# A change to a kernel

A Trainium2 kernel in Tile for eight cores. Each change is traced through the code before it is run; then its result is given, and at the end why.

## The inputs

From the reference program:

~~~python
D_MODEL = 1024
BATCH = 1
SEQ = 1024
DEPTH = 1
GRID_W = 64
CTX_LEN = 256
D_MIX = D_MODEL
D_SSM = D_MIX // 2
SSM_HEADDIM = 64
SSM_HEADS = D_SSM // SSM_HEADDIM
SSM_STATE = 128
SSM_GROUPS = 2
SSM_CONV = 5
SSD_CHUNK = 128
XBC_DIM = D_SSM + 2 * SSM_GROUPS * SSM_STATE
D_CONV = D_MIX - D_SSM
CONV_WIDTH = 31
IN_COLS = D_SSM + XBC_DIM + 2 * SSM_HEADS + 2 * D_CONV
PEER_HEADS = 8
PEER_KEY_DIM = 256
N_KEYS = 128
N_EXPERTS = N_KEYS * N_KEYS
PEER_TOPK = 16
PEER_BLOCK = 128
EPS = 1e-6
kernel_name = "hymba_ssd_conformer_peer_dit_layer"
_first_inputs = setup_float32
~~~

The reference program's inputs, by name, type and shape, before any split over the cores:

~~~text
x: bfloat16 [1, 1024, 1024]
c: bfloat16 [1, 1024]
ctx: bfloat16 [1, 256, 1024]
c_ctx: bfloat16 [1024]
ada_w: bfloat16 [1, 1024, 6144]
ada_b: bfloat16 [1, 6144]
norm1_w: bfloat16 [1, 1024]
norm2_w: bfloat16 [1, 1024]
w_in: bfloat16 [1, 1024, 2576]
ssm_conv_w: bfloat16 [1, 5, 1024]
ssm_conv_b: bfloat16 [1, 1024]
ssm_dt_bias: bfloat16 [1, 2, 8]
ssm_a_log: bfloat16 [1, 2, 8]
ssm_d: bfloat16 [1, 8]
ssm_norm_w: bfloat16 [1, 512]
cfm_conv_w: bfloat16 [1, 31, 512]
cfm_conv_b: bfloat16 [1, 512]
cfm_ln_w: bfloat16 [1, 512]
cfm_ln_b: bfloat16 [1, 512]
w_out: bfloat16 [1, 1024, 1024]
peer_wq: bfloat16 [1, 1024, 2048]
peer_subkeys: bfloat16 [1, 8, 2, 128, 128]
peer_u: bfloat16 [1, 16384, 1024]
peer_v: bfloat16 [1, 16384, 1024]
final_norm_w: bfloat16 [1024]
~~~

## The kernel

This version passes the check below. Parts that the changes do not touch are left out, as marked.

~~~python
import numpy as np
import ml_dtypes
import concourse.bass as bass
import concourse.tile as tile
from concourse import mybir
BF = mybir.dt.bfloat16
F32 = mybir.dt.float32
I32 = mybir.dt.int32
AF = mybir.ActivationFunctionType
OP = mybir.AluOpType
AX = mybir.AxisListType
RG = [list(range(8))]
CAND = [16 // (a + 1) for a in range(8)]
NC = 50
def input_shard_spec():
    ax = ("core_a", "core_b", "hbm")
    return {
        "peer_u": (None, ax, None),
        "peer_v": (None, ax, None),
    }
def _tables():
    i = np.arange(128)
# ... lines 23 to 45 left out
def kernel(tc, ins, outs):
    nc = tc.nc
    V, S, G, PE, SP = nc.vector, nc.scalar, nc.gpsimd, nc.tensor, nc.sync
    UNQ = nc.scalar
# ... lines 50 to 57 left out
    with es:
        C = es.enter_context(tc.sbuf_pool(name="const", bufs=1))
        PS = es.enter_context(tc.psum_pool(name="ps", bufs=1))
        P = es.enter_context(tc.sbuf_pool(name="persist", bufs=1))
        def bank(shape, dtype=F32, name="bank", tag="b"):
            return PS.tile(shape, dtype, name=name, tag=tag, bufs=4 if tag == "b" else 2)
        def mm(o, l, r, start, stop):
            PE.matmul(o, l, r, start=start, stop=stop)
        segs, cur = {}, [None, 0]
        def seg(name):
            ins_ = nc.cur_bb.bb.instructions
            if cur[0] is not None:
                segs.setdefault(cur[0], []).extend(ins_[cur[1]:])
            cur[0], cur[1] = name, len(ins_)
        def order(eng, *names, ready=False):
            et = eng.engine
            skip = () if ready else tc._collective_ready_signals
            ls = [[i for i in segs[n] if i.engine == et and i.name not in skip] for n in names]
            ls = [x for x in ls if x]
            for a, b in zip(ls, ls[1:]):
                for i in b:
                    for k in a:
                        tc.add_manual_dep(i, k.name, mybir.DependencyInfo(mybir.DependencyClass.NoSync, mybir.DependencyReason.DATA),
                                          reason="order")
        uid = [0]
        def rsqrt(s0, s1, r, eps):
            uid[0] += 1
            u = uid[0]
            v, y, t = (W.tile([128, 1], F32, name=f"r{c}{u}", tag=f"r{c}1") for c in "vyt")
            V.tensor_scalar(v[r], s0, s1, eps, OP.add, OP.add)
            V.tensor_scalar(y[r].bitcast(I32), v[r].bitcast(I32), -0.5, float(0x5F3759DF), OP.mult, OP.add)
            for _ in range(2):
                V.tensor_tensor(t[r], y[r], y[r], OP.mult)
                V.scalar_tensor_tensor(t[r], t[r], -0.5, v[r], OP.mult, OP.mult)
                V.scalar_tensor_tensor(y[r], t[r], 1.5, y[r], OP.add, OP.mult)
            return y
        cb = C.tile([128, 4, 128], BF, name="cb")
        ci = C.tile([128, 180], I32, name="ci")
        cc = C.tile([128, 16], F32, name="cc")
        ident, iota_b, mskF, mskB = cb[:, 0, :], cb[:, 1, :], cb[:, 2, :], cb[:, 3, :]
        xt = P.tile([128, 1024], BF, name="xt")
        skT = P.tile([128, 16, 128], BF, name="skT")
        xo = P.tile([128, 1024], F32, name="xo")
        g2b = P.tile([128, 1024], BF, name="g2b")
        fwb = P.tile([128, 1024], BF, name="fwb")
        h2T = P.tile([128, 8, 128], BF, name="h2T")
        uvb = P.tile([128, 16384], BF, name="uvb")
        big = P.tile([128, 24576], BF, name="big")
        t16 = P.tile([128, 8192], BF, name="t16")
# ... lines 107 to 117 left out
        M = mx.enter_context(tc.sbuf_pool(name="mixer", bufs=1))
        W = mx.enter_context(tc.sbuf_pool(name="work", bufs=2))
        xw = M.tile([128, 2, 512], BF, name="xw")
        xd = M.tile([128, 2, 512], BF, name="xd")
        ST = M.tile([128, 2, 8, 128], BF, name="ST")
        sc0 = M.tile([128, 128], BF, name="sc0")
        sN = M.tile([128, 128], BF, name="sN")
        sA = M.tile([128, 128], BF, name="sA")
        sB = M.tile([128, 128], BF, name="sB")
        sC = M.tile([17, 256], BF, name="sC")
        sH = M.tile([31, 256], BF, name="sH")
        sD = M.tile([16, 128], BF, name="sD")
        V.memset(sD[:], 0.0)
        act0 = M.tile([1, 2], F32, name="act0")
        V.memset(act0[:], 0.0)
        S.activation(act0[:, 1:2], act0[:, 0:1], AF.Tanh)
        xh = W.tile([4, 1024], BF, name="xh", tag="xn", bufs=2)
        rowb = xo[:].bitcast(BF)[0:1, 0:1728]
        srow = M.tile([1, 40], BF, name="srow")
        w_out = M.tile([128, 8, 1024], BF, name="w_out")
# ... lines 138 to 165 left out
        smT = C.tile([128, 50], F32, name="smT")
        ctT = C.tile([128, 18], F32, name="ctT")
        hp = tc.high_priority(offset=9000)
        hp.__enter__()
        pt = bank([128, 1024], BF)
        PE.transpose(pt[:, 0:18], sc0[0:18, :], cb[0:18, 0, 0:18])
        V.tensor_copy(ctT[:], pt[:, 0:18])
        th = W.tile([128, 16], F32, name="th_c")
        sc2 = C.tile([128, 2, 8], BF, name="sc2")
# ... lines 175 to 180 left out
        modm = C.tile([128, 2, 2], F32, name="modm")
        moda = C.tile([128, 8, 4], F32, name="moda")
# ... lines 183 to 195 left out
        pt = bank([128, 1024], BF)
        PE.transpose(pt[:, 0:12], sN[0:12, :], cb[0:12, 0, 0:12])
        n1T = C.tile([128, 12], F32, name="n1T")
        V.tensor_copy(n1T[:], pt[:, 0:12])
        def prs(o, ss, eps, V=V):
            p, n = o.shape
            v = W.tile([128, 2], F32, name="pv_", bufs=3)
            V.tensor_scalar(v[0:p, 0:n], ss, eps, None, OP.add)
            quake(o, v[0:p, 0:n], V)
        mh = C.tile([128, 2], F32, name="mh")
        G.memset(mh[:], -0.5)
        def grs(o, ss, eps):
            p, n = o.shape
            v = W.tile([128, 2], F32, name="pv_", bufs=3)
            G.tensor_scalar(v[0:p, 0:n], ss, eps, None, OP.add)
            G.tensor_tensor(o, v[0:p, 0:n], mh[0:p, 0:n], OP.pow)
        def quake(o, v, V=V):
            p, n = o.shape
            t = W.tile([128, 2], F32, name="pt_", bufs=3)[0:p, 0:n]
# ... lines 215 to 224 left out
        ssx = C.tile([128, 8], F32, name="ssx")
        rsx = C.tile([128, 8], F32, name="rsx")
        xn = W.tile([128, 1024], BF, name="xn", tag="xn", bufs=2)
        junk = W.tile([128, 1024], BF, name="junk", bufs=1)
# ... lines 229 to 236 left out
        for k in range(8):
            PE.transpose(pxs[k // 4][:, k % 4, :], xn[:, k * 128:(k + 1) * 128], ident)
        seg("sqh")
        junk = W.tile([128, 1024], BF, name="junk", bufs=1)
# ... lines 241 to 246 left out
        xnh = W.tile([4, 1024], BF, name="xnh", tag="xn", bufs=2)
# ... lines 248 to 251 left out
        for k in range(8):
            PE.transpose(ph[:, k, :], xnh[:, k * 128:(k + 1) * 128], cb[0:4, 0, 0:4])
        for q in range(2):
            junk = W.tile([128, 1024], BF, name="junk", bufs=1)
# ... lines 256 to 259 left out
        cvT = C.tile([128, 112], F32, name="cvT")
        pt = bank([128, 1024], BF, tag="v")
        PE.transpose(pt[:, 0:40], sB[0:40, :], cb[0:40, 0, 0:40])
        V.tensor_scalar(cvT[:, 0:40], pt[:, 0:40], 0.5, None, OP.mult)
        for j in range(8):
# ... lines 265 to 273 left out
        for j in range(2):
            PE.transpose(pt[:, j * 32:j * 32 + 31], sH[:, j * 128:(j + 1) * 128], cb[0:31, 0, 0:31])
        V.tensor_scalar(cvT[:, 40:102].rearrange("p (j k) -> p j k", j=2), pt[:, 0:64].rearrange("p (j k) -> p j k", j=2)[:, :, 0:31], 0.5, None, OP.mult)
        pt = bank([128, 1024], BF, tag="u")
        PE.transpose(pt[:, 0:10], sD[0:10, :], cb[0:10, 0, 0:10])
        V.tensor_scalar(cvT[:, 102:112], pt[:, 0:10], 0.5, None, OP.mult)
        dgc = M.tile([128, 2, 5, 128], BF, name="dgc")
        vvT = C.tile([128, 34], F32, name="vvT")
        pt = bank([128, 1024], BF, tag="u")
        for j in range(2):
            PE.transpose(pt[:, j * 32:j * 32 + 17], sC[:, j * 128:(j + 1) * 128], cb[0:17, 0, 0:17])
        V.tensor_scalar(vvT[:].rearrange("p (j k) -> p j k", j=2), pt[:, 0:64].rearrange("p (j k) -> p j k", j=2)[:, :, 0:17], 0.5, None, OP.mult)
        seg(None)
        hlf2 = C.tile([1, 128], BF, name="hlf2")
        one1 = C.tile([35, 128], BF, name="one1")
        hlf1 = C.tile([1, 128], BF, name="hlf1")
        V.memset(hlf1[:], 0.5)
        V.memset(one1[:], 1.0)
        cf = C.tile([128, 5, 128], F32, name="cf")
        triF, triB, sGT, sLT, ones32 = (cf[:, q, :] for q in range(5))
        neg = C.tile([128, 2, 128], BF, name="neg")
# ... lines 295 to 301 left out
        zp = M.tile([128, 2, 18, 64], BF, name="uva")
        V.memset(zp[:, :, 0], 0.0)
        V.memset(zp[:, :, 17], 0.0)
        uph = M.tile([128, 2, 2, 94], BF, name="uph")
        V.memset(uph[:], 0.0)
        xcT = M.tile([128, 2, 260], BF, name="xcT")
# ... lines 308 to 311 left out
        abc = C.tile([128, 16], F32, name="abc")
        dbc = C.tile([128, 8], F32, name="dbc")
# ... lines 314 to 318 left out
        ws1 = C.tile([128, 2, 8], F32, name="ws1")
# ... lines 320 to 330 left out
        uns = [W.tile([128, 1024], BF, name="un", bufs=3) for _ in range(3)]
        for un in uns:
# ... lines 333 to 347 left out
        def diags(dst, src, lo, hi, n):
            for o in range(lo, hi, n):
                m = min(n, hi - o)
                G.tensor_tensor(dst[:, o:o + m], ident.unsqueeze(1).to_broadcast([128, m, 128]),
                                src[:, o:o + m].unsqueeze(2).to_broadcast([128, m, 128]), OP.mult)
# ... lines 353 to 364 left out
        hT = M.tile([128, 8, 132], BF, name="hT")
# ... lines 366 to 371 left out
        hh = W.tile([128, 8, 4], F32, name="hh", bufs=1)
# ... lines 373 to 381 left out
        for q in range(2):
# ... lines 383 to 385 left out
            xc = W.tile([128, 1024], BF, name="xc", tag="xn", bufs=2)
# ... lines 387 to 389 left out
            for k in range(8):
                PE.transpose(pc[:, k, :], xc[:, k * 128:(k + 1) * 128], ident)
            seg(None)
            pcx.append(pc)
        seg(None)
        hp.__exit__(None, None, None)
        hp = tc.high_priority(offset=4000)
        hp.__enter__()
        g1b = M.tile([128, 1024], BF, name="g1b")
        modf = C.tile([128, 16], BF, name="modf")
# ... lines 400 to 402 left out
        def softplus(o, ps, n):
            ab_ = W.tile([128, 32], F32, name="spa")
            u = W.tile([128, 32], F32, name="spu")
            y = W.tile([128, 32], F32, name="spy")
            e = W.tile([128, 32], F32, name="spe")
            f = W.tile([128, 32], F32, name="spf")
# ... lines 409 to 425 left out
        xbT = M.tile([128, 8, 132], BF, name="xbT")
        for j0 in (0, 3, 6):
# ... lines 428 to 438 left out
            if j0 == 0:
                dt = C.tile([128, 16], F32, name="dt")
                ac = C.tile([128, 16], F32, name="ac")
# ... lines 442 to 447 left out
                acum = C.tile([128, 32], F32, name="acum")
                nac = C.tile([128, 16], F32, name="nac")
                V.tensor_copy(acum[:], pk[:, 0:32])
                V.tensor_scalar(nac[:], acum[:, 0:16], -1.0, None, OP.mult)
                stm = M.tile([128, 8, 132], BF, name="stm")
                ets = C.tile([128, 16], F32, name="ets")
                eac = C.tile([128, 16], F32, name="eac")
                wst = C.tile([128, 16], F32, name="wst")
                t3 = W.tile([128, 16], F32, name="t3", bufs=1)
# ... lines 457 to 461 left out
        def silu2(o, ps, n, tag="th512"):
            t = W.tile([128, 384 if tag == "thc" else 512], F32, name="ths", tag=tag, bufs=1 if tag == "thc" else 2)
            S.activation(t[:, 0:n], ps, AF.Tanh)
            V.scalar_tensor_tensor(o, t[:, 0:n], 1.0, ps, OP.add, OP.mult)
        def conv_t(src, j0, nj, t0, o):
            p = bank([128, 512], name="pcv")
            mm(p[:, 0:nj * 128], hlf1[:], rowb[:, j0 * 128:(j0 + nj) * 128], True, False)
            for j in range(nj):
                for k in range(5):
                    mm(p[:, j * 128:(j + 1) * 128], src[:, j0 + j, t0 + k:t0 + k + 128], dgx[:, j0 + j, k], False, j == nj - 1 and k == 4)
            silu2(o, p[:, 0:nj * 128], nj * 128)
        xs = M.tile([128, 512], BF, name="xs")
        Bn = M.tile([128, 256], BF, name="Bn")
        BCT = M.tile([128, 4, 128], BF, name="BCT")
        conv_t(xbT, 4, 2, 0, Bn[:])
        conv_t(xbT, 0, 4, 0, xs[:])
        def hb(ap):
            return ap.unsqueeze(2).to_broadcast([128, 8, 64])
# ... lines 480 to 494 left out
        sk = M.tile([128, 16, 128], BF, name="sk")
        rcv = M.tile([128, 8, 132], BF, name="rcv")
# ... lines 497 to 515 left out
        pt = bank([128, 1024], BF, tag="u")
        PE.transpose(pt[:, 0:20], sA[0:20, :], cb[0:20, 0, 0:20])
        V.tensor_copy(smT[:, 0:8], pt[:, 0:8])
        lnh = C.tile([128, 12], F32, name="lnh")
        V.tensor_scalar(lnh[:], pt[:, 8:20], 0.5, None, OP.mult)
        catT = M.tile([128, 8, 128], BF, name="catT")
# ... lines 522 to 536 left out
        dtc = C.tile([128, 2, 16], F32, name="dtc")
        acc = C.tile([128, 2, 16], F32, name="acc")
# ... lines 539 to 547 left out
        wsc = C.tile([128, 4, 8], F32, name="wsc")
        wc = C.tile([128, 4], F32, name="wc")
# ... lines 550 to 557 left out
        hp.__enter__()
        seg('ctx2')
        pxc = bank([128, 2, 256], name="pxc")
        for j, m in ((0, 128), (1, 64)):
# ... lines 562 to 572 left out
        xbc = M.tile([128, 2, 192], BF, name="xbc")
# ... lines 574 to 576 left out
        xwc = M.tile([128, 2, 2, 64], BF, name="xwc")
# ... lines 578 to 580 left out
        snd = M.tile([128, 8, 2, 64], BF, name="snd")
# ... lines 582 to 595 left out
        modn = C.tile([128, 4, 2], F32, name="modn")
        modb = C.tile([128, 8, 8], F32, name="modb")
        V.scalar_tensor_tensor(modn[:], par[:, 0:8].rearrange("p (i c) -> p i c", c=2), 0.5,
                               n1T[:, 8:12].unsqueeze(2).to_broadcast([128, 4, 2]), OP.mult, OP.add)
        seg("c1b")
        with tc.collective(replica_groups=RG, shared_outs=[modb[:]], sems=1, stream="c1b") as c1b:
            n1b = c1b.remote_dma_broadcast_einops(modb[:], modn[:].rearrange("p i c -> p (i c)"),
                                                  remote_sem=c1b.sems[0], repeat="R p f -> S p R f")
            c1b.wait_inc(c1b.sems[0], n1b, acquire=[modb[:]])
        seg(None)
        pga = bank([128, 512], name="pga", tag="u")
        pgb = bank([128, 512], name="pgb", tag="u")
        seg("glu")
        for pg, base in ((pgb, 512), (pga, 0)):
            for j in (2, 3, 0, 1):
                for k in range(8):
                    mm(pg[:, j * 128:(j + 1) * 128], w_g[:, k, base + j * 128:base + (j + 1) * 128], hT[:, k, 2:130], k == 0, k == 7)
        seg(None)
        thg = W.tile([128, 512], F32, name="thg", tag="thg", bufs=1)
        um = M.tile([128, 2, 128], BF, name="um")
        seg('um')
        S.activation(thg[:], pgb[:], AF.Tanh, scale=0.5)
        V.scalar_tensor_tensor(um[:].rearrange("p a t -> p (a t)"), thg[:, 256:512], 1.0, pga[:, 256:512], OP.add, OP.mult)
        seg(None)
        seg("c2")
        with tc.collective(replica_groups=RG, shared_outs=[zp[:]], sems=1, stream="c2") as c2:
            n2 = c2.remote_dma_broadcast_einops(zp[:, :, 1:17, :].rearrange("p k r c -> p k (r c)"), um[:],
                                                remote_sem=c2.sems[0], repeat="R p k t -> S p k (R t)")
            c2.wait_inc(c2.sems[0], n2, acquire=[zp[:]])
        seg(None)
        hp.__exit__(None, None, None)
        for j in range(2):
            V.scalar_tensor_tensor(uph[:, j, :, 15:79], thg[:, j * 128:(j + 1) * 128].rearrange("p (r c) -> p r c", c=64), 1.0,
                                   pga[:, j * 128:(j + 1) * 128].rearrange("p (r c) -> p r c", c=64), OP.add, OP.mult)
        seg("modf")
        modr = modb[:].rearrange("p r (i c) -> p (r i) c", c=2)
        V.tensor_copy(modf[:, 0:8], modr[:, 0:8, 0])
        V.tensor_copy(modf[:, 8:16], modr[:, 24:32, 0])
        seg(None)
        seg("g1b")
        for w, dst in ((0, g1b),):
            for q in range(2):
                p = bank([128, 512], name="pgb2", tag="u")
                for k in range(4):
                    mm(p[:, k * 128:(k + 1) * 128], modf[:, w + q * 4 + k:w + q * 4 + k + 1].to_broadcast([128, 128]), ident, True, True)
                S.copy(dst[:, q * 512:(q + 1) * 512], p[:])
        seg(None)
        G.tensor_copy(dgh[0:1, 40:62, 0], stm[0:1, 0, 0:22])
        seg("dgh2")
        diags(dgh, cvT[:, 40:102], 40, 62, 4)
        seg(None)
        order(G, "rwp", "dgh2")
        G.tensor_copy(dgv[0:1, 16:34, 0], dgh[0:1, 44:62, 0])
        diags(dgv, vvT[:], 16, 34, 4)
        hp = tc.high_priority(offset=3000)
        hp.__enter__()
        seg('rec')
        et = rcv[:, :, 128:132].bitcast(F32)
        for n in range(7):
            c = n
            V.scalar_tensor_tensor(snd[:, c + 1, 0], snd[:, c, 0], et[:, c, 0:1], rcv[:, c, 0:64], OP.mult, OP.add)
            c = 7 - n
            V.scalar_tensor_tensor(snd[:, c - 1, 1], snd[:, c, 1], et[:, c, 1:2], rcv[:, c, 64:128], OP.mult, OP.add)
        seg(None)
        hp.__exit__(None, None, None)
        sin = M.tile([128, 8, 2, 64], BF, name="sin")
        seg("c4")
        with tc.collective(replica_groups=RG, shared_outs=[sin[:]], sems=1, stream="c4") as c4:
            n4 = c4.remote_dma_broadcast_einops(sin[:].rearrange("p h d c -> p h (d c)"), snd[:].rearrange("p h d c -> p h (d c)"),
                                                remote_sem=c4.sems[0], rearrange="R p S f -> S p R f")
            c4.wait_inc(c4.sems[0], n4, acquire=[sin[:]])
        seg(None)
        seg('dgv')
        V.tensor_copy(dgv[0:1, 0:16, 0], stm[0:1, 0, 0:16])
        for n in range(16):
            V.tensor_scalar(dgv[:, n], ident, vvT[:, n:n + 1], None, OP.mult)
        seg(None)
        UT = [k3(u) for u in UTs]
        id2 = M.tile([128, 128], BF, name="id2")
        def put(e, un, eng, ident=ident):
            p = bank([128, 8, 128], BF, name="put", tag="u")
            for k in range(8):
                PE.transpose(p[:, k], un[:, k * 128:(k + 1) * 128], ident)
            (S.copy if eng == 0 else V.tensor_copy)(UT[e], p[:])
        def un_load(q, un, e):
            q.dma_start(un, ins["peer_u"][0, e * 128:(e + 1) * 128, :])
        seg("xd")
        for d in range(2):
            V.tensor_tensor(v3(xd[:, d]), v3(xs[:]), hb(dt[:, d * 8:d * 8 + 8]), OP.mult)
        seg("y0")
        y0 = fwb[:].bitcast(F32)
        V.tensor_tensor(v3(y0), v3(xs[:]), hb(dbc[:]), OP.mult)
        seg(None)
        for k in range(8):
            for q in range(2):
                i = k * 2 + q
                seg(("fold0" if i < 2 else "fold") if i < 4 else "vf%d" % ((i >= 7) + (i >= 12)))
                (G if i < 4 else V).tensor_tensor(w_out[:, k, q * 512:(q + 1) * 512], w_out[:, k, q * 512:(q + 1) * 512], g1b[:, q * 512:(q + 1) * 512], OP.mult)
        seg(None)
        hp = tc.high_priority(offset=2000)
        hp.__enter__()
        seg('pz')
        pz = bank([128, 512], name="pz")
        for k in range(8):
            mm(pz[:], hT[:, k, 2:130], w_z[:, k], k == 0, k == 7)
        thz = W.tile([128, 512], F32, name="thz", tag="th512")
        zs = M.tile([128, 512], BF, name="zs")
        S.activation(thz[:], pz[:], AF.Tanh, scale=0.5)
        V.scalar_tensor_tensor(zs[:], thz[:], 1.0, pz[:], OP.add, OP.mult)
        seg(None)
        seg('prb')
        for d in range(2):
            for q in range(2):
                p = bank([128, 4, 128], name="prb")
                mm(p[:], one1[32:35], rw[:, q * 4:q * 4 + 4, d * 128:(d + 1) * 128], True, False)
                mm(p[:], ident, neg[:, d].unsqueeze(1).to_broadcast([128, 4, 128]), False, True)
                for h in range(4):
                    c = d * 8 + q * 4 + h
                    S.activation(ST[:, d, q * 4 + h], p[:, h], AF.Exp, bias=nac[:, c:c + 1])
        V.memset(hlf2[:], 0.5)
        seg(None)
        seg('pbct')
        p = bank([128, 512], name="pbct")
        for j in range(4):
            o = p[:, j * 128:(j + 1) * 128]
            mm(o, rowb[:, (4 + j) * 128:(5 + j) * 128], hlf2[:], True, False)
            for k in range(5):
                mm(o, dgx[:, 4 + j, k], xbT[:, 4 + j, k:k + 128], False, k == 4)
        silu2(BCT[:].rearrange("p a b -> p (a b)"), p[:], 512)
        seg(None)
        seg('pbc')
        pbc = bank([128, 512], name="pbc")
        for g in range(2):
            mm(pbc[:, g * 128:(g + 1) * 128], BCT[:, g], BCT[:, 2 + g], True, True)
        BC = M.tile([128, 2, 128], BF, name="BC")
        S.copy(BC[:].rearrange("p g l -> p (g l)"), pbc[:, 0:256])
        for d in range(2):
            for q in range(2):
                V.tensor_tensor(ST[:, d, q * 4:q * 4 + 4], ST[:, d, q * 4:q * 4 + 4], BC[:, q].unsqueeze(1).to_broadcast([128, 4, 128]), OP.mult)
        seg(None)
        seg('pyd')
        ez = M.tile([128, 2, 512], BF, name="ez")
        for d in range(2):
            V.tensor_tensor(v3(ez[:, d]), v3(zs[:]), hb(eac[:, d * 8:d * 8 + 8]), OP.mult)
        pyd = bank([128, 512], name="pyd")
        for h in range(8):
            for d in range(2):
                mm(pyd[:, h * 64:(h + 1) * 64], ST[:, d, h], xd[:, d, h * 64:(h + 1) * 64], d == 0, d == 1)
        V.tensor_tensor(y0, y0, pyd[:], OP.add)
        V.tensor_tensor(y0, y0, zs[:], OP.mult)
        seg(None)
        hp.__exit__(None, None, None)
        lu = [big[:, 16384 + i * 1024:17408 + i * 1024] for i in range(8)]
        seg("lds")
        lv = big[:, 16384:24576].rearrange("p (e d) -> p e d", e=8)
        uv = ins["peer_u"][0].rearrange("(e p) d -> p e d", p=128)
        seg("lvg")
        V.tensor_copy(lv[0:1, 0:8:3, 0], snd[0:1, 0, 1, 0:3])
        seg("lv")
        SP.dma_start(lv[:, 0:3], uv[:, 3:6])
        SP.dma_start(lv[:, 3:8], uv[:, 11:16])
        seg("sk")
        SP.dma_start(sk[:], ins["peer_subkeys"][0].rearrange("h q k d -> k (h q) d"))
        seg("wq")
        for k in range(0, 8, 4):
            SP.dma_start(wq[:, k:k + 4], ins["peer_wq"][0].rearrange("(k p) c -> p k c", p=128)[:, k:k + 4])
        seg(None)
        with tc.high_priority(offset=4000):
            seg('poff')
            for d in range(2):
                po = bank([128, 512], name="poff")
                for g in range(2):
                    mm(po[:, g * 256:(g + 1) * 256], BCT[:, 2 + g], sin[:, g * 4:g * 4 + 4, d], g == 0, g == 1)
                yt = W.tile([128, 512], F32, name="yt", tag="th512")
                V.tensor_tensor(yt[:], po[:], ez[:, d], OP.mult)
                V.tensor_tensor(y0, y0, yt[:], OP.add)
            seg(None)
            seg('gn')
            gy = y0
            ssg = C.tile([128, 2], F32, name="ssg")
            rg = C.tile([128, 2], F32, name="rg")
            for g in range(2):
                junk = W.tile([128, 1024], BF, name="junk", bufs=1)
                S.activation(junk[:, 0:256], gy[:, g * 256:(g + 1) * 256], AF.Square, accum_out=ssg[:, g:g + 1])
            grs(rg[:], ssg[:], 1024e-6)
            gn = h2T[:].rearrange("p k t -> p (k t)")[:, 512:1024]
            for g in range(2):
                V.tensor_scalar(gn[:, g * 256:(g + 1) * 256], gy[:, g * 256:(g + 1) * 256], rg[:, g:g + 1], 32.0, OP.mult, OP.mult)
            seg(None)
            seg('pgt')
            pgt = bank([128, 4, 128], BF, name="pgt")
            for j in range(4):
                PE.transpose(pgt[:, j], gn[:, j * 128:(j + 1) * 128], ident)
            V.tensor_tensor(catT[:, 0:4], pgt[:], lnh[:, 8:12].unsqueeze(2).to_broadcast([128, 4, 128]), OP.mult)
            seg(None)
        pcf = bank([128, 512], name="pcf", tag="v")
        pch = bank([128, 2, 2, 64], name="pch", tag="v")
        for j in range(2):
            seg("pch%d" % j)
            for k in range(31):
                mm(pch[:, j], dgh[:, j * 31 + k], uph[:, j, :, k:k + 64], k == 0, k == 30)
        seg(None)
        seg('pcf')
        mm(pcf[:], one1[0:1], rowb[:, 1024:1536], True, False)
        cvh = M.tile([128, 256], BF, name="cvh")
        seg("cvh")
        V.tensor_copy(cvh[:], pch[:].rearrange("p a b c -> p (a b c)"))
        seg("pcf")
        for j in range(2):
            mm(pcf[:, j * 128:(j + 1) * 128], cvh[:, j * 128:(j + 1) * 128], ident, False, False)
        for j in range(2):
            for k in range(17):
                mm(pcf[:, 256 + j * 128:384 + j * 128], zp[:, j, k:k + 2, :], dgv[:, j * 17 + k], False, j == 1 and k == 16)
        seg(None)
        seg('ln')
        st = W.tile([128, 6], F32, name="bnst")
        mv = W.tile([128, 2], F32, name="mv")
        rl = W.tile([128, 1], F32, name="rl")
        seg("bn")
        V.bn_stats(st[:], pcf[:])
        V.bn_aggr(mv[:], st[:])
        seg("ln")
        grs(rl[:], mv[:, 1:2], 1e-6)
        ln = h2T[:].rearrange("p k t -> p (k t)")[:, 0:512]
        V.tensor_scalar(ln, pcf[:], mv[:, 0:1], rl[:, 0:1], OP.subtract, OP.mult)
        seg(None)
        seg('plt')
        plt = bank([128, 4, 128], BF, name="plt", tag="v")
        for j in range(4):
            PE.transpose(plt[:, j], ln[:, j * 128:(j + 1) * 128], ident)
        seg(None)
        seg('lt')
        lt = W.tile([128, 4, 128], F32, name="lt", tag="th512")
        ltt = W.tile([128, 4, 128], F32, name="ltt", tag="th512")
        for j in range(4):
            S.activation(lt[:, j], plt[:, j], AF.Identity, bias=lnh[:, 4 + j:5 + j], scale=lnh[:, j:j + 1])
        S.activation(ltt[:], lt[:], AF.Tanh)
        V.scalar_tensor_tensor(catT[:, 4:8].rearrange("p a b -> p (a b)"), ltt[:].rearrange("p a b -> p (a b)"), 1.0,
                               lt[:].rearrange("p a b -> p (a b)"), OP.add, OP.mult)
        seg(None)
        ws2 = C.tile([128, 8], F32, name="ws2")
        V.scalar_tensor_tensor(ws2[:], modr[:, 16:24, 0], 1.0, smT[:, 0:8], OP.add, OP.mult)
        V.tensor_scalar(ws2[:], ws2[:], 32.0, None, OP.mult)
        with tc.high_priority(offset=-2000):
            for e in range(3):
                seg("pt%d" % e)
                put(e, uns[e], int(e >= 1))
            seg(None)
        with tc.high_priority(offset=-1000):
            for i, e in enumerate((3, 4, 5, 11, 12, 13, 14, 15)):
                seg("pt%d" % e)
                put(e, lu[i], int(e in (5, 11, 12, 14, 15)))
            seg(None)
        seg("ring")
        ring = [W.tile([128, 1024], BF, name="un", bufs=3) for _ in range(3)]
        for i in range(3):
            un_load(SP, ring[i][:], 6 + i)
        for i in range(2):
            un_load(SP, lu[i], 9 + i)
        seg(None)
        pops = []
        for q in range(2):
            seg("pops%d" % q)
            p = bank([128, 512], name="pop")
            sl = slice(q * 512, (q + 1) * 512)
            mm(p[:], ident, xt[:, sl], True, False)
            for k in (0, 1, 2, 3):
                mm(p[:], catT[:, k], w_out[:, k, sl], False, False)
            pops.append(p)
        seg(None)
        with tc.high_priority(offset=4000):
            ss2 = C.tile([128, 4], F32, name="ss2")
            seg('popc')
            for q in range(2):
                p = pops[q]
                sl = slice(q * 512, (q + 1) * 512)
                for k in (4, 5, 6, 7):
                    mm(p[:], catT[:, k], w_out[:, k, sl], False, k == 7)
                junk = W.tile([128, 1024], BF, name="junk", bufs=1)
                S.activation(junk[:, 0:512], p[:], AF.Square, accum_out=ss2[:, q:q + 1])
            seg(None)
            seg("n2a")
            V.tensor_scalar(ss2[:, 2:3], ss2[:, 0:1], ss2[:, 1:2], 1024e-6, OP.add, OP.add)
            seg("n2")
            G.tensor_tensor(ss2[:, 3:4], ss2[:, 2:3], mh[:, 0:1], OP.pow)
            xn2 = W.tile([128, 1024], BF, name="xn2", tag="xn", bufs=2)
            V.tensor_scalar(xn2[:, 0:512], pops[0][:], ss2[:, 3:4], None, OP.mult)
            S.activation(xn2[:, 512:1024], pops[1][:], AF.Copy, scale=ss2[:, 3:4])
            ph2 = [bank([128, 4, 128], BF, name="ph2", tag="v") for _ in range(2)]
            for k in range(8):
                PE.transpose(ph2[k // 4][:, k % 4, :], xn2[:, k * 128:(k + 1) * 128], ident)
            for k in range(8):
                if k < 4:
                    V.tensor_scalar(h2T[:, k], ph2[0][:, k], ws2[:, k:k + 1], modr[:, 8 + k, 0:1], OP.mult, OP.add)
                else:
                    S.activation(h2T[:, k], ph2[1][:, k - 4], AF.Identity, bias=modr[:, 8 + k, 0:1], scale=ws2[:, k:k + 1])
            for q in range(2):
                V.tensor_copy(xo[:, q * 512:(q + 1) * 512], pops[q][:])
            seg(None)
            h2a = t16[:].rearrange("p (r k t) -> p r k t", r=8, k=8)
            seg("c5")
            with tc.collective(replica_groups=RG, shared_outs=[h2a], sems=1, stream="c5") as c5:
                n5 = c5.remote_dma_broadcast_einops(t16[:].rearrange("p (r f) -> p r f", r=8), h2T[:].rearrange("p k t -> p (k t)"),
                                                    remote_sem=c5.sems[0], repeat="R p f -> S p R f")
                c5.wait_inc(c5.sems[0], n5, acquire=[h2a])
            seg(None)
        V.tensor_copy(id2[0:1, 0:8], h2T[0:1, :, 0])
        V.tensor_copy(id2[:], ident)
        with tc.high_priority(offset=0):
            for q in range(2):
                seg("psk%d" % q)
                p = bank([128, 8, 128], BF, name="psk", tag="u")
                for k in range(8):
                    PE.transpose(p[:, k], sk[:, q * 8 + k], ident)
                S.copy(skT[:, q * 8:(q + 1) * 8], p[:])
                seg(None)
        with tc.high_priority(offset=0):
            for i in range(3):
                seg("pt%d" % (6 + i))
                put(6 + i, ring[i], i % 2, id2[:])
                seg(None)
        for i, e in enumerate((9, 10)):
            seg("pt%d" % e)
            put(e, lu[i], e % 2, id2[:])
            seg(None)
        mx.close()
        R = es.enter_context(tc.sbuf_pool(name="peer", bufs=1, reuse_waits="tile"))
        W = es.enter_context(tc.sbuf_pool(name="work2", bufs=2, reuse_waits="tile"))
        qT = R.tile([128, 16, 128], BF, name="qT", tag="qi")
        for m in range(4):
            p = bank([128, 4, 128], name="pq")
            for i in range(4):
                seg("q%d" % (m * 4 + i))
                for k in range(8):
                    c0 = (m * 4 + i) * 128
                    mm(p[:, i], wq[:, k, c0:c0 + 128], h2T[:, k], k == 0, k == 7)
            seg(None)
            (V.tensor_copy if m % 2 == 0 else S.copy)(qT[:, m * 4:m * 4 + 4], p[:])
        order(V, "dgx0", "xn", "dgx1", "xnhv", "hT", "abc", "dgx2", "dgx3", "xc")
        order(V, "hT", "bk", "dgx2")
        order(V, "dgx3", "dgx4", "dgx5", "dgx6", "dgx7")
        order(S, "sqh", "dgx1", "hT", "dgx2")
        order(PE, "px", "bk", "pxb0")
        order(PE, "pxb0", "pxb3", "pxb6", "pc")
        order(V, "dgv", "rec")
        order(V, "xd", "modf", "um", "rec", "lvg", "pz", "y0", "vf0", "vf1", "pbct", "vf2", "pbc", "cvh", "poff", "bn", "pt1", "pt2", "ln", "gn", "pgt", "lt", "pt5", "pt11", "pt12", "n2a", "pt14", "n2")
        order(PE, "ctx2", "phc")
        order(PE, "glu", "g1b", "pz", "prb")
        order(PE, "ctx2", "prb", "pbct", "pch0", "pbc", "pch1", "pyd", "poff", "pcf", "pt0", "pt1", "pt2", "pt3", "pt4", "plt", "pgt", "pops0", "pt5", "pops1", "pt11", "popc", "pt12", "pt13", "pt14", "pt15", "psk0", "n2")
        order(S, "ctx2", "um", "pz", "prb")
        order(S, "wsc", "prb")
        order(S, "gn", "pt0", "pt3", "pt4", "lt", "popc", "pt13", "n2")
        order(SP, "wol", "rw", "uns", "lv", "sk", "wq", "ring")
        order(G, "fold0", "c2", "c4", "fold")
        order(G, "c4", "c5", ready=True)
        fill = ["psk1"] + ["pt%d" % e for e in (6, 7, 8, 9, 10)]
        seq = ["n2"]
        for i in range(16):
            seq += ["q%d" % i] + (fill[i - 1:i] if i else [])
        order(PE, *seq)
        order(S, "n2", "psk0", "psk1")
        order(V, "n2", "pt15")
        sv = R.tile([128, 16, 16], F32, name="sv")
        for m in range(4):
            p = bank([128, 4, 128], name="psc")
            for i in range(4):
                mm(p[:, i], qT[:, m * 4 + i], skT[:, m * 4 + i], True, True)
            pk_ = W.tile([128, 4, 128], I32, name="spk", bufs=1)
            V.scalar_tensor_tensor(pk_[:], p[:].bitcast(I32), -128, ci[:, 0:128].unsqueeze(1).to_broadcast([128, 4, 128]),
                                   OP.bitwise_and, OP.bitwise_or)
            for i in range(4):
                x = pk_[:, i].bitcast(F32)
                a = m * 4 + i
                tm = W.tile([128, 128], F32, name="tm", bufs=4)
                V.max(sv[:, a, 0:8], x)
                V.match_replace(tm[:], sv[:, a, 0:8], x, -3.0e38)
                V.max(sv[:, a, 8:16], tm[:])
        ii = R.tile([128, 256], I32, name="ii")
        i12 = R.tile([128, 8, 2, 16], BF, name="i12")
        V.tensor_scalar(ii[:], sv[:].rearrange("p a b -> p (a b)").bitcast(I32), 127, None, OP.bitwise_and)
        V.tensor_copy(i12[:].rearrange("p a b c -> p (a b c)"), ii[:])
        cand = R.tile([128, 8, NC], F32, name="cand")
        s4 = sv[:].rearrange("p (h q) k -> p h q k", q=2)
        off = 0
        for a in range(8):
            n = CAND[a]
            V.tensor_tensor(cand[:, :, off:off + n], s4[:, :, 0, a:a + 1].to_broadcast([128, 8, n]), s4[:, :, 1, 0:n], OP.add)
            off += n
        V.tensor_tensor(cand[:, :, off:off + 8], s4[:, :, 0, 8:16], s4[:, :, 1, 0:1].to_broadcast([128, 8, 8]), OP.add)
        cp = R.tile([128, 8, NC], I32, name="cp")
        V.scalar_tensor_tensor(cp[:], cand[:].bitcast(I32), -256, ci[:, 128:128 + NC].unsqueeze(1).to_broadcast([128, 8, NC]),
                               OP.bitwise_and, OP.bitwise_or)
        best = R.tile([128, 8, 16], F32, name="best")
        for h in range(8):
            x = cp[:, h].bitcast(F32)
            tm = W.tile([128, NC], F32, name="tm2", bufs=4)
            V.max(best[:, h, 0:8], x)
            V.match_replace(tm[:], best[:, h, 0:8], x, -3.0e38)
            V.max(best[:, h, 8:16], tm[:])
        gt = R.tile([128, 8, 16], F32, name="gt")
        gs = R.tile([128, 8], F32, name="gs")
        V.tensor_tensor(gt[:], best[:], best[:, :, 0:1].to_broadcast([128, 8, 16]), OP.subtract)
        S.activation(gt[:], gt[:], AF.Exp)
        V.tensor_reduce(gs[:], gt[:], AX.X, OP.add)
        V.reciprocal(gs[:], gs[:])
        trp = R.tile([128, 3, 128], BF, name="trp")
        V.tensor_tensor(trp[:, 2].rearrange("p (h k) -> p h k", h=8), gt[:], gs[:].unsqueeze(2).to_broadcast([128, 8, 16]), OP.mult)
        ab = R.tile([128, 2, 128], I32, name="ab")
        abf = R.tile([128, 2, 128], BF, name="abf")
        bi = best[:].rearrange("p h k -> p (h k)").bitcast(I32)
        V.tensor_scalar(ab[:, 0], bi, 255, 4, OP.bitwise_and, OP.logical_shift_right)
        V.tensor_scalar(ab[:, 1], bi, 15, None, OP.bitwise_and)
        V.tensor_copy(abf[:], ab[:])
        e4 = [late[:, 16384 + q * 2048:16384 + (q + 1) * 2048] for q in range(4)]
        ia = late[:, 0:2048].rearrange("p (a m) -> p a m", a=16)
        G.tensor_copy(ia, iota_b[:, 0:16].unsqueeze(2).to_broadcast([128, 16, 128]))
        iot = R.tile([128, 128, 16], BF, name="iot", tag="qi")
        for q in range(2):
            x = e4[2 + q].rearrange("p (a h k) -> p a h k", a=16, h=8)
            G.tensor_copy(x, i12[:, :, q, :].rearrange("p h a -> p a h").unsqueeze(3).to_broadcast([128, 16, 8, 16]))
        G.tensor_copy(iot[:], iota_b.unsqueeze(2).to_broadcast([128, 128, 16]))
        for q in range(2):
            oh = e4[q].rearrange("p (a m) -> p a m", a=16)
            V.tensor_tensor(oh, abf[:, q].unsqueeze(1).to_broadcast([128, 16, 128]), ia, OP.is_equal)
            V.tensor_tensor(oh, oh, e4[2 + q].rearrange("p (a m) -> p a m", a=16), OP.mult)
            for n in (8, 4, 2):
                V.tensor_tensor(oh[:, 0:n], oh[:, 0:n], oh[:, n:2 * n], OP.add)
            V.tensor_tensor(trp[:, q], oh[:, 0], oh[:, 1], OP.add)
        ptr = bank([128, 3, 128], BF, name="ptr")
        for q in range(3):
            PE.transpose(ptr[:, q], trp[:, q], ident)
        trT = R.tile([128, 3, 128], BF, name="trT")
        V.tensor_copy(trT[:], ptr[:])
        Gr = []
        for j in range(4):
            gsn = late[:, (j % 2) * 4096:(j % 2 + 1) * 4096].rearrange("p (i t) -> p i t", t=32)
            for q in range(2):
                e1 = e4[q * 2].rearrange("p (i t) -> p i t", t=16)
                e2 = e4[q * 2 + 1].rearrange("p (i t) -> p i t", t=16)
                tb = lambda w: trT[:, w, j * 32 + q * 16:j * 32 + q * 16 + 16].unsqueeze(1).to_broadcast([128, 128, 16])
                V.tensor_tensor(e1, iot[:], tb(0), OP.is_equal)
                V.tensor_tensor(e2, iot[:], tb(1), OP.is_equal)
                V.tensor_tensor(e2, e2, tb(2), OP.mult)
                for b in range(4):
                    p = bank([128, 4, 128], name="pG")
                    for t in range(4):
                        mm(p[:, t], e2[:, :, b * 4 + t], e1[:, :, b * 4 + t], True, True)
                    t0 = q * 16 + b * 4
                    S.copy(gsn[:, :, t0:t0 + 4].rearrange("p i t -> p t i"), p[:])
            gr = R.tile([128, 8, 512], BF, name=f"gr{j}")
            Gr.append(gr)
            with tc.collective(replica_groups=RG, shared_outs=[gr[:]], sems=1) as cj:
                nj = cj.remote_dma_broadcast_einops(gr[:], gsn.rearrange("p (s i) t -> p s (i t)", s=8), remote_sem=cj.sems[0],
                                                    rearrange="R p S f -> S p R f")
                cj.wait_inc(cj.sems[0], nj, acquire=[gr[:]])
        A = R.tile([128, 16, 8, 128], BF, name="A")
        UO = (0, 1, 2, 3, 4, 5, 11, 12, 13, 14, 15, 6, 7, 8, 9, 10)
        for e in UO:
            for hf in range(2):
                p = bank([128, 512], name="pu", tag="u")
                for k in range(8):
                    mm(p[:].rearrange("p (r t) -> p r t", r=4), UT[e][:, k], h2a[:, hf * 4:hf * 4 + 4, k, :], k == 0, k == 7)
                S.activation(A[:, e, hf * 4:hf * 4 + 4, :], p[:].rearrange("p (r t) -> p r t", r=4), AF.Gelu)
        G.tensor_tensor(g2b[:].rearrange("p (k c) -> p k c", c=128), ident.unsqueeze(1).to_broadcast([128, 8, 128]),
                        modf[:, 8:16].unsqueeze(2).to_broadcast([128, 8, 128]), OP.mult)
        Vt = []
        for e in UO:
            SP.dma_start(UTs[e], ins["peer_v"][0, e * 128:(e + 1) * 128, :])
        Vt = UTs
        SP.dma_start(fwb[:], ins["final_norm_w"][:].partition_broadcast(128))
        seg("fwbs")
        G.tensor_scalar(fwb[:], fwb[:], 32.0, None, OP.mult)
        seg(None)
        order(G, "n2", "c5", "fwbs")
        fin = late[:, 8192:16384].rearrange("p (r d) -> p r d", r=8)
        yo = xo
        yf = late[:, 0:2048].bitcast(F32)
        so = R.tile([128, 1024], BF, name="so")
        ssf = R.tile([128, 4], F32, name="ssf")
        ov = out[0].rearrange("(r j t) d -> j t r d", j=4, t=32)
        PIECES = [[(0, 4), (4, 8)]] * 3 + [[(0, 4), (4, 6), (6, 8)]]
        def tsum(j, i):
            d0, d1 = PIECES[j][i]
            x = RJ[j][:, :, d0 * 32:d1 * 32]
            seg(f"ts{j}{i}")
            for n in (4, 2, 1):
                V.tensor_tensor(x[:, 0:n], x[:, 0:n], x[:, n:2 * n], OP.add)
            seg(None)
        def tmul(j, i):
# ... lines 1085 to 1088 left out
            for d in range(d0, d1):
                PE.matmul(p[r, (d - d0) * 128:(d - d0 + 1) * 128], RJ[j][:, 0, d * 32:(d + 1) * 32], g2b[:, d * 128:(d + 1) * 128],
                          start=True, stop=True, tile_position=(0, 32 * j))
            seg(f"tm{j}{i}")
# ... lines 1093 to 1117 left out
        def a2a(j, h, lo, hi):
            sj = e4[j % 2].rearrange("p (r f) -> p r f", r=8)[:, :, lo:hi]
            rj = e4[2 + j % 2].rearrange("p (r f) -> p r f", r=8)[:, :, lo:hi]
            seg(f"a2a{j}{h}")
            with tc.collective(replica_groups=RG, shared_outs=[rj], sems=1, stream=f"a2a{h}") as cj:
                nj = cj.remote_dma_broadcast_einops(rj, sj, remote_sem=cj.sems[0], rearrange="R p S f -> S p R f")
                cj.wait_inc(cj.sems[0], nj, acquire=[rj])
            seg(None)
        RJ = [e4[2 + j % 2].rearrange("p (r f) -> p r f", r=8) for j in range(4)]
# ... lines 1127 to 1164 left out
        for j in range(1, 4):
            order(PE, f"v{j}4", f"tp{j - 1}0", f"tp{j - 1}1", f"v{j}6")
            order(V, f"ev{j}2", f"ts{j - 1}0", f"ts{j - 1}1", f"tm{j - 1}0", f"tm{j - 1}1", *(["ts30"] if j == 3 else []), f"te{j - 1}", *([f"ev{j}6"] if j < 3 else []))
            order(G, f"ag{j - 1}", f"a2a{j}{j // 3 * 2}")
        order(PE, "v36", "tp30", "tp31")
        order(S, "tm20", "tm21", "ev36")
        order(V, "te2", "ts31", "tm30", "tm31", "ts32", "tm32")
~~~

## The check

Each version is built for the chip and then run in the instruction-level simulator with its race detector on. The run must end, and the outputs must be finite and agree with the reference within bounds. A version can fail by a data race, a semaphore race, a deadlock, NaN or inf, wrong values, a read of memory that it has not written, or a refusal by the build. The simulator fills memory that was never written with NaN and refuses most reads of bytes that still belong to an earlier tile. Tile gives a tile its slot at its first write; tiles of one tag take their slots in the order in which the code first writes them, while other ready work may be reordered; a deadlock over slots is found when the kernel is built.

## Change 1, to the kernel above

~~~diff
--- before.py
+++ after.py
@@ -733,10 +733,11 @@
             for q in range(2):
                 V.tensor_tensor(ST[:, d, q * 4:q * 4 + 4], ST[:, d, q * 4:q * 4 + 4], BC[:, q].unsqueeze(1).to_broadcast([128, 4, 128]), OP.mult)
         seg(None)
-        seg('pyd')
+        seg('ez')
         ez = M.tile([128, 2, 512], BF, name="ez")
         for d in range(2):
             V.tensor_tensor(v3(ez[:, d]), v3(zs[:]), hb(eac[:, d * 8:d * 8 + 8]), OP.mult)
+        seg('pyd')
         pyd = bank([128, 512], name="pyd")
         for h in range(8):
             for d in range(2):
@@ -762,13 +763,17 @@
         seg(None)
         with tc.high_priority(offset=4000):
             seg('poff')
+            yts = []
             for d in range(2):
                 po = bank([128, 512], name="poff")
                 for g in range(2):
                     mm(po[:, g * 256:(g + 1) * 256], BCT[:, 2 + g], sin[:, g * 4:g * 4 + 4, d], g == 0, g == 1)
                 yt = W.tile([128, 512], F32, name="yt", tag="th512")
                 V.tensor_tensor(yt[:], po[:], ez[:, d], OP.mult)
-                V.tensor_tensor(y0, y0, yt[:], OP.add)
+                yts.append(yt)
+            seg("ysum")
+            G.tensor_tensor(yts[0][:], yts[0][:], yts[1][:], OP.add)
+            V.tensor_tensor(y0, y0, yts[0][:], OP.add)
             seg(None)
             seg('gn')
             gy = y0
@@ -938,10 +943,10 @@
         order(PE, "px", "bk", "pxb0")
         order(PE, "pxb0", "pxb3", "pxb6", "pc")
         order(V, "dgv", "rec")
-        order(V, "xd", "modf", "um", "rec", "lvg", "pz", "y0", "vf0", "vf1", "pbct", "vf2", "pbc", "cvh", "poff", "bn", "pt1", "pt2", "ln", "gn", "pgt", "lt", "pt5", "pt11", "pt12", "n2a", "pt14", "n2")
+        order(V, "xd", "modf", "um", "rec", "lvg", "pz", "y0", "ez", "vf0", "pbct", "vf1", "pbc", "poff", "cvh", "pyd", "ysum", "vf2", "bn", "pt1", "pt2", "ln", "gn", "pgt", "lt", "pt5", "pt11", "pt12", "n2a", "pt14", "n2")
         order(PE, "ctx2", "phc")
-        order(PE, "glu", "g1b", "pz", "prb")
-        order(PE, "ctx2", "prb", "pbct", "pch0", "pbc", "pch1", "pyd", "poff", "pcf", "pt0", "pt1", "pt2", "pt3", "pt4", "plt", "pgt", "pops0", "pt5", "pops1", "pt11", "popc", "pt12", "pt13", "pt14", "pt15", "psk0", "n2")
+        order(PE, "glu", "pz", "g1b", "prb")
+        order(PE, "ctx2", "prb", "pbct", "pch0", "pbc", "poff", "pch1", "pyd", "pcf", "pt0", "pt1", "pt2", "pt3", "pt4", "plt", "pgt", "pops0", "pt5", "pops1", "pt11", "popc", "pt12", "pt13", "pt14", "pt15", "psk0", "n2")
         order(S, "ctx2", "um", "pz", "prb")
         order(S, "wsc", "prb")
         order(S, "gn", "pt0", "pt3", "pt4", "lt", "popc", "pt13", "n2")
~~~

### Trace

1. The diff, hunk by hunk.
 - Hunk 1: the segment `'pyd'` is split. The two `ez` products go to a new segment `'ez'`; `pyd = bank(...)`, its 16 matmuls and the two `y0` updates stay in `'pyd'`. PSUM tag "b"; SBUF `ez`, `y0`.
 - Hunk 2: the `poff` loop keeps both `yt` tiles (tag "th512", pool W, bufs=2) in `yts`. A new segment `"ysum"` adds them on G into `yts[0]`, then V adds that into `y0` once.
 - Hunk 3, V list: "ez" comes after "y0"; vf0, pbct, vf1, pbc, poff, cvh, pyd, ysum, vf2, bn is the new sequence.
 - Hunk 3, PE lists: "pz" moves before "g1b", and "poff" moves from after "pyd" to between "pbc" and "pch1".

2. The segment bookkeeping. `seg(name)` flushes the instructions since the last call into the earlier name. `seg('pyd')` closes "ez" with two V instructions and no PE instruction; `seg("ysum")` closes "poff" with four matmuls and two V products. "ysum" holds one G and one V instruction. `order(V, ...)` keeps only V instructions, so the G add is not chained by that list. Every name in the new lists has been recorded by the time `order` runs, after `mx.close()`. No missing key.

3. The G add `G.tensor_tensor(yts[0][:], yts[0][:], yts[1][:], OP.add)`. Are the operands legal? Both are SBUF F32 `[128, 512]` tiles; PSUM is not involved, and GpSimd may not touch PSUM, as the Trainium skill states on its PSUM page. Both inputs are written whole by the V products before it, and the in-place output covers the same elements. V reads `yts[0]` afterwards, and Tile puts the semaphore there. Arithmetic: the old form was (y0 + yt0) + yt1, the new one y0 + (yt0 + yt1); an fp32 rounding difference only.

4. `y0` values. Before: the `pyd` segment does y0 += pyd, y0 *= zs, then poff adds yt0, yt1. Each yt is `po * ez[d]`, and ez already contains zs. After: "pyd" precedes "ysum" both in code and in the V list, so the product with zs still lands before the poff sum. The poff V products no longer touch y0, so running them before pyd's update does not change the value.

5. Tag "th512", two slots. First writes in code order near the change: `thz` (pz), `ths` (pbct's `silu2`), yt0, yt1, lt, ltt. yt0 takes thz's slot, released after `zs`; yt1 takes ths's slot, released after the BCT product. V list: pz and pbct both precede poff, so both slots are free. lt and ltt need the slots of yt0 and yt1, released by the V op of ysum and by the G add. "lt" is after "ysum" in the V list and S writes lt after plt, long after. Holding both yt tiles takes exactly the two slots. This closes.

6. "pz" before "g1b" on PE. `g1b` uses tag "u"; `pz` uses tag "b". Their slots do not compete. The g1b tiles need the slots of pga and pgb, which the um and uph products on V and the Tanh on S release; none of these needs pz. V's list has modf before um, then pz, so V's pz product, which now can be early on PE, still follows. g1b on PE needs modf from V, and `modf` depends on c1b, not on pz. prb follows g1b; nothing before it waits on prb. This closes.

7. PE list: "pbc", "poff", "pch1", "pyd". What edges does it make? `for a, b in zip(ls, ls[1:])` adds an edge from every instruction of `b` to every one of `a`. So pch1's 31 matmuls follow poff's four, and pyd's 16 follow pch1's. By two edges: all poff matmuls come before any pyd matmul.

8. Which PSUM tags are these? `bank(shape, dtype=F32, name="bank", tag="b")` with `bufs=4 if tag == "b"`. `pyd = bank([128, 512], name="pyd")` passes no tag: "b". `po = bank([128, 512], name="poff")` passes no tag: "b". Both share the four-slot tag.

9. In which order does the code first write them? Tag "b" around here: pz, prb ×4, pbct, pbc, pyd, poff(d=0), poff(d=1), pgt, pop ×2. Pyd's first write, `mm(pyd[:, 0:64], ST[:, 0, 0], xd[:, 0, 0:64], True, False)` at h=0, stands in the code before poff's first, `mm(po[:, 0:256], BCT[:, 2], sin[:, 0:4, 0], True, False)` at d=0, g=0. The diff moves no code block: `po` is still written after the pyd segment in the text.

10. Does the order of first writes within a tag bind? The check says that tiles of one tag are first written in the order in which the code writes them. So poff(0)'s first matmul waits for pyd's first matmul to have taken its slot. Step 7 makes pyd's first matmul wait for pch1, and pch1 for all poff matmuls. The cycle: pyd first write → pch1 → poff(0) first write → pyd first write. It does not depend on how many of the four slots are free: with pbct and pbc released there may be several, yet the sequence of first writes is still pyd, then poff. Priority (`offset=4000` for poff against 2000 for pyd) cannot lift a tag's sequence either.

11. Could the old list have held such an inversion harmlessly? Old: "pch1", "pyd", "poff", "pcf", matching code order pyd, poff, poff. Other tag "b" names in that list: prb, pbct, pbc, pgt, pops0, pops1, each in code order. Tag "v": pch is written before pcf in the code although `pcf`'s tile() call comes first; the slot comes at first write, and the list runs pch0, pch1, pcf, plt, n2. Tag "u": pt0 to pt5, pt11 to pt15, psk0, in code order. So the moved "poff" is the only inversion within a tag in this list.

12. The V list is checked for its own cycles. "poff" on V needs poff on PE and `ez`, which comes earlier. "cvh" needs pch1; "pyd" on V needs pyd on PE; "ysum" needs the G add, which needs both yt. Vf2 after ysum is needed only by w_out readers: pops1 and the later groups. G's lists for fold, c2, c4 do not name the add, and c4 precedes poff through `sin`. Consistent apart from the PE cycle.

13. Weighing. Operands, values, the th512 slots and the g1b move all close. The PE order against the tag "b" first-write order is a cycle on every schedule, found while the kernel is scheduled, before any simulated instruction could race or read stale data. The forecast is a deadlock over slots at the build: pyd must be written first for its bank, but its matmuls are told to follow poff's.

Verdict before the run: it deadlocks (chance of passing: 4 in 100).

### Result

The version deadlocked.

~~~text
concourse.bass_interp.DeadlockException: Deadlock detected!
Tile un_1312 (needed by I-1315, InstDMACopy from kernel.py::681) is waiting for a slot of tag 'un' (without tag= or offset=, a tile's tag is its name) of pool 'work' (bufs=3); all of that tag's slots are held by un_344, un_345, un_346.
If the tiles on a line above must be live at the same time, raise bufs= for their tag or give some of them another tag.
Core 0, ins I-934, InstTensorTensor from kernel.py::693 deadlocked waiting for instruction I-1056, InstTensorTensor from kernel.py::776 to start in instruction I-934
Core 0, ins I-935, InstTensorTensor from kernel.py::693 deadlocked waiting for instruction I-1056, InstTensorTensor from kernel.py::776 to start in instruction I-935
Core 0, ins I-1021, InstMatmult from kernel.py::65 deadlocked waiting for instruction I-1133, InstMatmult from kernel.py::65 to start in instruction I-1021
Core 0, ins I-1021, InstMatmult from kernel.py::65 deadlocked waiting for instruction I-1111, InstMatmult from kernel.py::65 to start in instruction I-1021
Core 0, ins I-1021, InstMatmult from kernel.py::65 deadlocked waiting for instruction I-1124, InstMatmult 
~~~

## Trying a fix

Step 10 found it: I-1021 is likely a `pyd` matmul, held by `pch1` matmuls I-1133, I-1111 and I-1124. I-934 and I-935, likely `vf2`, await `ysum`'s I-1056; `un_1312` follows. The message is cut. Tag "u" frees `po` from `pyd`'s sequence and keeps the new order.

~~~diff
--- before.py
+++ after.py
@@ -766,5 +766,5 @@
             yts = []
             for d in range(2):
-                po = bank([128, 512], name="poff")
+                po = bank([128, 512], name="poff", tag="u")
                 for g in range(2):
                     mm(po[:, g * 256:(g + 1) * 256], BCT[:, 2 + g], sin[:, g * 4:g * 4 + 4, d], g == 0, g == 1)
~~~

In tag "u" the two `po` tiles follow the two `pgb2` tiles and precede `pt0`, in the code and on PE alike. The `S.copy` calls of `g1b` free both slots, and the V products of `poff` free them again for the transposes. Tag "b" then runs `pbc`, `pyd`, `pgt`. The shape is one bank, so PSUM does not grow. The remaining risk is a second order cycle, or a left-out user of the tag; neither is apparent. Chance of passing: 87 in 100.

The patched version passed the check.

The run confirms that taking `po` out of tag "b" removes the deadlock with both order lists kept; it was a run of the check, not on a chip. The patch cures the fault for the check and gives up no part of the change. It does tie `po` to the two slots of tag "u": its first writes wait for the `g1b` copies, and `pt0` and `pt1` for the V products of `poff`.

## Why change 1 failed

The check states the deciding rule: tiles of one tag are first written in the order in which the code writes them. An order list may not ask for the reverse, directly or through a segment between, and free slots do not help. Before the change, the PE list ran "pch1", "pyd", "poff", the code's own order for the `pyd` tile and the two `po` tiles of the default tag.

On a chip. The build stops while the instructions are being ordered, so no program exists and nothing reaches a chip.

The trace in hindsight. Steps 7 to 10 decided it: list edges from poff through pch1 to pyd, against first-write order in tag "b".

Step 12 is false where it says "Vf2 after ysum is needed only by w_out readers: pops1 and the later groups". vf2 is i = 12 to 15, so k = 6 and 7, while pops1 reads k = 0 to 3; `for k in (4, 5, 6, 7)` in popc is the reader. Step 11's list of the other tag "b" names is incomplete: it leaves out ctx2, whose `pxc` also takes the default tag. It comes first in both the list and the code, so no inversion was missed. The verdict is untouched.

The failing run's printed part does not name tag "b" or show poff waiting for pyd. The second run bears that link out, since the tag of `po` was all that the patch changed. The patched version keeps the ez split, the G add, the pz move and both moves of "poff".

To carry over. When an order list moves a segment, check that segments whose instructions on that list's engine first write tiles of one pool tag still come in the order in which the code first writes those tiles, including through segments placed between them.
